# A change to a kernel

A Trainium2 kernel in raw Bass. Each change is traced through the code before it is run; then its result is given, and at the end why.

## The inputs

From the reference program:

~~~python
D_MODEL = 1024
BATCH = 1
SEQ = 256
DEPTH = 1
GRID_W = 64
HEAD_DIM = 64
NA_HEADS = 8
NA_WIN_H = 8
NA_WIN_W = 16
GQA_HEADS = 8
GQA_KV_HEADS = 2
Q_BLOCK = 128
ROPE_THETA = 10000.0
PEER_HEADS = 8
PEER_NKEYS = 128
PEER_EXPERTS = PEER_NKEYS * PEER_NKEYS
PEER_QDIM = 256
PEER_HALF = PEER_QDIM // 2
PEER_TOPK = 16
PEER_CHUNK = 128
EPS = 1e-6
NA_WIDTH = NA_HEADS * HEAD_DIM
GQA_Q_WIDTH = GQA_HEADS * HEAD_DIM
GQA_KV_WIDTH = GQA_KV_HEADS * HEAD_DIM
IN_SPLITS = (NA_WIDTH, NA_WIDTH, NA_WIDTH, GQA_Q_WIDTH, GQA_KV_WIDTH, GQA_KV_WIDTH, D_MODEL, D_MODEL)
IN_WIDTH = sum(IN_SPLITS)
IN_SPLIT_POINTS = tuple(int(p) for p in np.cumsum(IN_SPLITS)[:-1])
GDN_HEADS = 4
GDN_DK = 128
GDN_DV = 128
HG_HEADS = 4
HG_DK = 128
HG_DV = 128
GDN_QK = GDN_HEADS * GDN_DK
GDN_V = GDN_HEADS * GDN_DV
HG_K = HG_HEADS * HG_DK
HG_V = HG_HEADS * HG_DV
D_MIX = GDN_V + HG_V
D_IN = 2 * GDN_QK + 2 * GDN_V + 2 * GDN_HEADS + 2 * HG_K + 2 * HG_V
CONV_K = 4
CHUNK = 64
N_EXPERTS = 64
def setup_inputs(seed=0):
    out = dict(first_inputs(seed))
    for name, value in second_inputs(seed + 1).items():
        if name != "x":
            out[name + "_2"] = value
    return out
def setup_inputs(seed=0):
    import zlib
    import numpy as np
    out = dict(_drawn_inputs(seed))
    spreads = {}
    factors = {'norm1_w_2': 3.744,
     'gdn_norm_w_2': 34.458,
     'hg_lb_2': 8.0,
     'hg_norm_w_2': 28.356,
     'final_norm_w_2': 8.798,
     'norm2_w_2': 8.0,
     'router_bias_2': 7.302}
    for name, (base, spread) in spreads.items():
        noise = np.random.default_rng([zlib.crc32(name.encode()), seed]).standard_normal(out[name].shape)
        drawn = base * np.exp(spread * noise) if base else spread * noise
        out[name] = jnp.asarray(drawn.astype(out[name].dtype))
    for name, factor in factors.items():
        out[name] = (out[name] * factor).astype(out[name].dtype)
    return out
~~~

## The kernel

This version passes the check below. Parts that the changes do not touch are left out, as marked.

~~~python
from contextlib import ExitStack
import numpy as np
import concourse.bass as bass
from concourse import mybir
F32 = mybir.dt.float32
F32R = mybir.dt.float32r
U32 = mybir.dt.uint32
I32 = mybir.dt.int32
BF16 = mybir.dt.bfloat16
ALU = mybir.AluOpType
ACT = mybir.ActivationFunctionType
AX = mybir.AxisListType.X
P = 128
SLOT = 2048
NS = 4
# ... lines 16 to 18 left out
PASSES = ((0, 0), (0, 1), (1, 0))
# ... lines 20 to 22 left out
ROWS = [("n1", 1024), ("n2", 1024), ("qn", 64), ("kn", 64), ("nf", 1024), ("n1b", 1024), ("gdn", 128), ("hg", 512), ("n2b", 1024),
        ("rb", 64), ("fin", 1024)]
def offsets(spec):
    at, out = 0, {}
    for name, n in spec:
        out[name] = (at, n)
        at += n
    return out, at
# ... lines 31 to 37 stand in the diff
             "tl exp": ("best exp", 5), "dt exp": ("best exp", 6), "o root": ("rope root", 3), "h root": ("gates", 4), "h made": ("w_in ev v", 7),
             "folded": ("best", 4), "lists back": ("mod back", 16), "vt": ("qp", 8),
             "shared act": ("c act", 1), "h mm": ("scores", 32), "v turned": ("weights turned", 32),
             "gates turned": ("yk turned", 4), "kk": ("merge mm", 8), "g out": ("out mm", 4), "sums": ("key mm", 8),
             "logits": ("mod mm", 8), "lmk": ("max", 32), "lb": ("yk", 4),
             "x back": ("x kept", 16), "gates block 0": ("spilled 0", 128), "gates block 1": ("spilled 1", 128),
             "choices": ("rope turned", 3), "sig": ("w_in ev a", 10), "turned choices": ("mod", 8), "quad": ("yt", 4), "quad mm": ("values", 32),
# ... lines 45 to 50 left out
        return CONTINUES[name][1] if name in CONTINUES else 0
# ... lines 52 to 56 left out
class Own:
    def __init__(self, eng, sems, name, count=()):
        self.e, self.sems, self.name, self.count, self.at = eng, sems, name, dict(count), None
    def step(self, inst, signal=None):
        signal = signal or self.name
        self.count[signal] = self.count.get(signal, 0) + 1
        inst.then_inc(self.sems(signal), 1)
        self.at = (signal, self.count[signal])
    def last(self):
        if self.at:
            self.wait_ge(*self.at)
    def wait_ge(self, signal, value):
        self.e.wait_ge(self.sems(signal), self.sems.base(signal) + value)
    def pass_fence(self):
        self.last()
        self.e.sem_inc(self.sems("fence"), 1)
    def fence(self, n, others):
        self.last()
        self.e.sem_inc(self.sems("fence"), 1)
        self.e.wait_ge(self.sems("fence"), n)
class Arena:
    def __init__(self, t, size):
        self.t, self.size, self.at = t, size, 0
# ... lines 80 to 91 left out
def program(nc, I, out):
    ctx = ExitStack()
    with ctx:
# ... lines 95 to 104 left out
        def place_pairs(stack, n):
            return (stack.enter_context(nc.sbuf_tensor(f"htr{n}", [P, 2, 8, 256], F32R)),
                    stack.enter_context(nc.sbuf_tensor(f"wr{n}", [P, 4, 2, 1024], F32R)))
        SCRATCH = 12288
        whole = ExitStack()
        big = whole.enter_context(nc.sbuf_tensor("big", [P, SIZE], F32))
# ... lines 111 to 119 left out
        with ExitStack() as pairs:
            pairs.enter_context(nc.sbuf_tensor("lead", [P, MOD_AT], F32))
            XP = pairs.enter_context(nc.sbuf_tensor("xp", [P, 2, 2048], F32R))
            pairs.enter_context(nc.sbuf_tensor("lead2", [P, PAIRS_AT - MOD_AT - 4096], F32))
            XL = pairs.enter_context(nc.sbuf_tensor("xl", [P, 2048], F32R))
            PR1 = pairs.enter_context(nc.sbuf_tensor("pr1", [P, 2, 256], F32R))
        ctx.enter_context(nc.sbuf_tensor("big_start", [P, CUT], F32))
        WX = ctx.enter_context(nc.sbuf_tensor("wx", [P, 3, 2, 1024], F32R))
        XR = ctx.enter_context(nc.sbuf_tensor("xr", [P, 2, 1024], F32R))
        PR = ctx.enter_context(nc.sbuf_tensor("pr", [P, 2, 256], F32R))
        HTR2, WR2 = place_pairs(ctx, 2)
        mem = Arena(big, SIZE)
        ring = mem(NS, SLOT)
        X = mem(2, 1024)
# ... lines 134 to 138 left out
        MOD = mem(6144)
# ... lines 140 to 146 left out
        def row(name):
            a, n = RO[name]
            return I["rows"][0:1, a:a + n].to_broadcast([P, n])
        def bc(a, shape):
            return a.to_broadcast(shape)
        ident, ones, eps, iota = const("ident"), const("ones"), const("eps"), const("iota")
# ... lines 153 to 156 left out
        units, at = [], {}
# ... lines 158 to 209 left out
        before = len(units)
        slots = list(units)
# ... lines 212 to 218 left out
        dense = units + [(src, ("flag", 1)) for src, _ in slots[before:before + NS]]
# ... lines 220 to 236 left out
        def bank(b):
            return ps[:, b, :]
# ... lines 239 to 242 left out
        def roots_A(A, call, src, junk, gate):
            for t in range(2):
                if gate:
                    A.wait_ge(gate[0], gate[1] + t * gate[2])
                A.last()
                A.step(A.e.activation(junk, src[:, t, :], ACT.Square, accum_out=SC[:, t:t + 1]))
                A.last()
                A.step(A.e.activation(SC[:, t:t + 1], SC[:, t:t + 1], ACT.Sqrt, bias=eps, scale=1.0 / 1024), "root")
        def scaled_V(V, call, t, dst, src, gain, signal=None):
            V.wait_ge("root", 2 * call + t + 1)
            V.step(V.e.reciprocal(SC[:, t:t + 1], SC[:, t:t + 1]))
            V.last()
            V.step(V.e.scalar_tensor_tensor(out=dst, in0=src, scalar=SC[:, t:t + 1], in1=gain, op0=ALU.mult,
                                            op1=ALU.mult), signal)
# ... lines 257 to 265 left out
        def turn_A(A, call, pairs):
            for t in range(2):
                for q in range(2):
                    A.wait_ge("turned", 4 * call + 2 * t + q + 1)
                    A.step(A.e.activation(pairs[:, 0, 4 * q:4 * q + 4, half_(t)], tiles(2 * t + q, 4), ACT.Copy), "turn hi")
        def turn_whole_A(A, call, whole, pair=None):
            for t in range(2):
                for q in range(2):
                    A.wait_ge("turned", 4 * call + 2 * t + q + 1)
# ... lines 275 to 277 left out
        def turn_V(V, pair, pairs):
            for t in range(2):
                for q in range(2):
                    cs, ns = slice(4 * q, 4 * q + 4), slice(t * 128, (t + 1) * 128)
                    V.wait_ge("turn hi", 4 * pair + 2 * t + q + 1)
# ... lines 283 to 294 left out
        def split_V(V, WR, name, j):
            u, n = LIN[name] + j, at[(name, j)]
            landed(V, n)
            for i in range(2):
                V.wait_ge("lin hi", 2 * u + i + 1)
# ... lines 300 to 316 left out
        mem.at = base0
# ... lines 318 to 320 left out
        mem.at = base0
# ... lines 322 to 333 left out
        mem.at = mark2 + 4864
# ... lines 335 to 337 left out
        mem.at = mark2 + 7936
# ... lines 339 to 347 left out
        def first_G(G):
            G.step(G.e.memset(MOD0, 0.0))
            G.last()
            G.e.dma_start(MOD0[0:1, :], I["b_ada"][:, 0:4096]).then_inc(s("b_ada"), 16)
            G.wait_ge("empty", 1)
            G.e.dma_start(lists.rearrange("(p e) o -> p (e o)", e=64), EMPTY.bitcast(U32)).then_inc(s("emptied"), 16)
        def first_A(A):
            A.e.dma_start(CST, I["consts"]).then_inc(s("const"), 16)
            A.e.dma_start(NR0, row("n1")).then_inc(s("row n"), 16)
            A.e.dma_start(VEC, I["vecs"]).then_inc(s("vec"), 16)
# ... lines 358 to 364 left out
        def first_V(V):
# ... lines 366 to 368 left out
            V.wait_ge("row n", 16)
# ... lines 370 to 383 left out
        def w_in_A(A):
            A.e.dma_start(BIAS, I["na_bias"]).then_inc(s("bias"), 16)
            A.e.dma_start(RW[:, 0:64], row("qn")).then_inc(s("row rope"), 16)
            A.e.dma_start(RW[:, 64:128], row("kn")).then_inc(s("row rope"), 16)
# ... lines 388 to 424 left out
        def squares_V(V, hs, signal=None):
# ... lines 426 to 429 left out
        def rope_V(V):
            V.wait_ge("rope root", 1)
            V.wait_ge("row rope", 32)
# ... lines 433 to 467 left out
        def rope_A(A, n):
            A.wait_ge("rope turned", 2 * n + 1)
            A.step(A.e.activation(QT[:, :, n * 128:(n + 1) * 128], tiles(7, 4), ACT.Copy, scale=0.125),
                   "rope root")
        def rope_keys_V(V):
            V.wait_ge("rope turned", 2)
# ... lines 474 to 504 left out
        def split_half_V(V, j, h):
            landed(V, at[("w_in", j)])
            V.wait_ge("lin hi", 2 * j + h + 1)
# ... lines 508 to 513 left out
        def mod_A(A, n):
            A.wait_ge("mod mm", n + 1)
# ... lines 516 to 521 left out
        mem.at = mark2
# ... lines 523 to 535 left out
        def attend_T(T):
            T.wait_ge("w_in ev a", 2)
            T.wait_ge("w_in ev v", 2)
            for i in range(NW_ + 4):
                if i < NW_:
# ... lines 541 to 544 left out
                    else:
                        if i == 16:
                            T.wait_ge("rope root", 3)
# ... lines 548 to 564 left out
                if 3 <= i < NW_ + 3:
# ... lines 566 to 571 left out
                    if j == 8:
                        T.wait_ge("rope root", 3)
# ... lines 574 to 584 left out
                if i == 10:
                    T.wait_ge("w_in ev a", 4)
                    rope_T(T, 2)
                    T.wait_ge("rope root", 2)
                    rope_T(T, 1)
                for n in SUMS_AT.get(i, ()):
                    if n >= 2:
                        T.wait_ge("mod", n - 1)
                    else:
                        T.wait_ge("mod part", 16)
# ... lines 595 to 602 left out
        def attend_A(A):
            A.wait_ge("rope ss", 1)
            A.step(A.e.activation(ss, ss, ACT.Sqrt, bias=eps, scale=1.0 / 64), "rope root")
            for i in range(NW_ + 3):
                if i < NW_:
# ... lines 608 to 610 left out
                    if i >= 4:
                        A.wait_ge("weights turned", i - 3)
                    A.step(A.e.activation(EB[:, i % 4, :], src, ACT.Exp, bias=MX[:, i:i + 1], accum_out=LS[:, i:i + 1]),
                           "exp")
                if 2 <= i <= NW_ + 1 and copied(i - 2)[0] == "et a":
                    j = i - 2
                    A.wait_ge("weights turned", j + 1)
# ... lines 618 to 636 left out
            A.e.dma_start(modrow, MOD0[0:1, :]).then_inc(s("mod stored"), 16)
        def attend_V(V):
            V.wait_ge("bias", 16)
            turning = rope_V(V)
            for i in range(NW_ + 4):
# ... lines 642 to 654 left out
                if 2 <= i <= NW_ + 1 and copied(i - 2)[0] == "et v":
                    j = i - 2
                    V.wait_ge("weights turned", j + 1)
# ... lines 658 to 668 left out
                if 3 <= i < NW_ + 3 and work[i - 3][2] == 7:
# ... lines 670 to 676 left out
                    if g:
                        V.wait_ge("yk turned", g)
# ... lines 679 to 682 left out
                if i >= 4 and work[i - 4][2] == 7:
                    kind, t, h = work[i - 4]
                    g = (i - 4) // 8
                    V.wait_ge("yk turned", g + 1)
                    V.step(V.e.tensor_copy(YT[:, kind, :, t * 128:(t + 1) * 128], tiles(6 + g % 2, 4)), "yt")
        SK = big[:, SK_AT:SK_AT + 2048].rearrange("p (a b) -> p a b", a=16)
        def merge_T(T):
            T.wait_ge("yt", 4)
            T.wait_ge("mod", 8)
# ... lines 692 to 729 left out
        def merge_A(A):
            A.step(A.e.activation(SM[:, 180:181], eps, ACT.Sqrt))
            A.wait_ge("yt", 4)
            A.e.dma_start(NR1, row("n2")).then_inc(s("row n2"), 16)
            A.e.dma_start(SK, I["subkeys"].rearrange("p (a b) -> p a b", a=16)).then_inc(s("subkeys"), 16)
# ... lines 735 to 737 left out
        mem.at = base
# ... lines 739 to 741 left out
        mem.at = base0
# ... lines 743 to 752 left out
        mem.at = base0 + (NA - SHIFT) * 256 - 9984
# ... lines 754 to 781 left out
        def best16(V, rows):
# ... lines 783 to 787 left out
            for n, (sc, s2, v0, v1, i0, i1) in enumerate(rows):
                V.wait_ge(firsts[0], firsts[1] - len(rows) + n + 1)
# ... lines 790 to 795 left out
            for n, (sc, s2, v0, v1, i0, i1) in enumerate(rows):
                V.wait_ge(less[0], less[1] - len(rows) + n + 1)
# ... lines 798 to 800 left out
            for n, (sc, s2, v0, v1, i0, i1) in enumerate(rows):
                V.wait_ge(seconds[0], seconds[1] - len(rows) + n + 1)
# ... lines 803 to 927 left out
        mem.at = base
        SH1, SC1, G1, SH2, SC2, G2 = [MOD[:, i * 1024:(i + 1) * 1024] for i in range(6)]
# ... lines 930 to 933 left out
        mem.at = SIZE - 2048
# ... lines 935 to 1134 left out
        mem.at = base
# ... lines 1136 to 1152 left out
        mem.at = SIZE - 2048
# ... lines 1154 to 1165 left out
        w8 = vec("w8").rearrange("p (k n) -> p k n", k=8)
# ... lines 1167 to 1171 left out
        def w_in2_T(T):
            for j in range(16):
# ... lines 1174 to 1203 left out
                if j == 14:
                    T.wait_ge("mod part", 24)
# ... lines 1206 to 1210 left out
        def w_in2_A(A):
            A.wait_ge("mod 2 zero", 1)
            A.e.dma_start(MOD2[0:1, :], I["b_ada"][:, 4096:6144]).then_inc(s("b_ada 2"), 16)
            A.e.dma_start(RWG[:, 0:128], row("gdn")).then_inc(s("row gdn"), 16)
            A.e.dma_start(RWG[:, 128:640], row("hg")).then_inc(s("row gdn"), 16)
            A.wait_ge("lb diff", 1)
# ... lines 1217 to 1219 left out
            for j in range(16):
# ... lines 1221 to 1226 left out
                if j == 15:
                    delta_ahead_A(A)
                    for n in range(4):
                        A.wait_ge("mod tail", n + 1)
                        A.step(A.e.activation(MOD[:, 4096 + n * 512:4096 + (n + 1) * 512], bank(n), ACT.Copy), "mod kept")
                A.wait_ge("lin mm", LIN["w_in2"] + j + 1)
                if j < 6:
                    A.step(A.e.activation(RAW[:, 2 * j:2 * j + 2, 3:259], p, ACT.Copy), "w_in2 ev a")
                    if j == 1:
                        A.wait_ge("decay raw", 1)
# ... lines 1237 to 1264 left out
                if j in (6, 7):
                    for n in (2 * j - 12, 2 * j - 11):
                        A.wait_ge("spread", n + 1)
                        dst = (BROW, GROW)[n // 2]
                        A.step(A.e.activation(dst[:, :, half_(n % 2)], heads(bank(1 + n % 3)), ACT.Copy), "spread ev")
                if j == 9:
                    A.wait_ge("lb", 1)
# ... lines 1272 to 1277 left out
        def w_in2_V(V):
            lb = vec("lb")
            cw = vec("conv").rearrange("p (c k) -> p c k", k=4)
            def diagonal(n, values, gain):
                if n >= 2:
                    V.wait_ge("spread", n - 1)
                V.step(V.e.tensor_tensor(DIAG[:, n % 2, :, :], bc(gain.unsqueeze(1), [P, 4, 128]),
                                         bc(values, [P, 4, 128]), ALU.mult), "diagonal")
            def scaled(n):
                w, t = (n - 4) // 2, n % 2
                o = QKV[:, 4 * w:4 * w + 4, half_(t)]
                V.wait_ge("spread", n + 1)
# ... lines 1290 to 1296 left out
            V.wait_ge("lb exp", 1)
# ... lines 1298 to 1303 left out
            V.step(V.e.tensor_scalar(OML, LBV, -1.0, 1.0, ALU.mult, ALU.add), "lb")
            for j in range(16):
# ... lines 1306 to 1319 left out
                if j == 0:
                    V.wait_ge("w8 mm", 1)
                    V.step(V.e.tensor_tensor(GLOG, raw8[:, :, 4:8], bc(vec("dt").unsqueeze(1), [P, 2, 4]), ALU.add),
                           "decay raw")
                if j == 4:
                    V.wait_ge("decay log", 1)
# ... lines 1326 to 1387 left out
        def forget_T(T):
# ... lines 1389 to 1407 left out
            T.wait_ge("h kb", 1)
# ... lines 1409 to 1428 left out
        def forget_V(V):
            lf = LF.rearrange("p h n -> p (h n)")
            def decays(k):
# ... lines 1432 to 1474 left out
            V.wait_ge("h tail", 1)
            V.step(V.e.tensor_copy(H_KT, bank(6)), "h kt")
            yield
            V.wait_ge("h tail", 2)
# ... lines 1479 to 1485 left out
            V.wait_ge("h root", 1)
# ... lines 1487 to 1507 left out
        def fold_G(G):
            G.wait_ge("row gdn", 32)
# ... lines 1510 to 1518 left out
        mem.at = mark3
# ... lines 1520 to 1545 left out
        def delta_ahead_V(V, n):
            if n == 0:
                V.wait_ge("spread ev", 4)
# ... lines 1549 to 1556 left out
            else:
                V.wait_ge("g eg", 1)
                V.wait_ge("g kb", 1)
# ... lines 1560 to 1564 left out
        def delta_T(T):
            other = forget_T(T)
            T.wait_ge("lengths", 4)
            T.wait_ge("g kb", 1)
            for i, rhs in enumerate((KBT, QN)):
# ... lines 1570 to 1575 left out
                if i == 0:
                    T.wait_ge("conv act", 12)
                    T.wait_ge("mod kept", 4)
# ... lines 1579 to 1658 left out
        def normed_V(V, t):
            V.wait_ge("o root", t + 1)
# ... lines 1661 to 1666 left out
        def delta_A(A):
            other = forget_A(A)
            for q in range(3):
                A.wait_ge("v turned", q + 1)
# ... lines 1671 to 1754 left out
        mem.at = mark3
        MT = mem(2, 2, 256)
        def back_A(A):
            A.e.dma_start(RWM[:, 0:1024], row("n2b")).then_inc(s("row r"), 16)
            A.e.dma_start(RWM[:, 1024:1088], row("rb")).then_inc(s("row r"), 16)
# ... lines 1760 to 1765 left out
        def back_V(V):
            turn_V(V, 3, HTR1)
            for j in range(4):
# ... lines 1769 to 1776 left out
                if j == 0:
                    V.wait_ge("row r", 32)
# ... lines 1779 to 1792 left out
        mem.size = CUT
        mem.at = base
        PM = mem(2, 64)
# ... lines 1796 to 1798 left out
        GK = mem(2, 8)
        GTT = mem(256)
        GT = mem(2, 64)
        RK = mem(2, 64)
        FLAG = mem(1)
        FLI = mem(1).bitcast(I32)
        HT = mem(8, 256)
        WRT = mem(8, 64)
        mem_branch = mem.at
        ROUT = mem(2, 1024)
# ... lines 1809 to 1831 left out
        def router_A(A):
            A.e.dma_start(WRT, I["router"].rearrange("p (k n) -> p k n", k=8)).then_inc(s("router"), 16)
# ... lines 1834 to 1841 left out
            A.wait_ge("shared up", 1)
# ... lines 1843 to 1875 left out
        def router_V(V):
# ... lines 1877 to 1931 left out
            V.wait_ge("token hi", 1)
# ... lines 1933 to 1943 left out
            V.wait_ge("shared up", 1)
            V.step(V.e.tensor_tensor(SHH, SHS, tiles(7), ALU.mult), "shared hid")
            V.wait_ge("gates turned", 1)
# ... lines 1947 to 1958 left out
        def shared_A(A):
            for t in range(2):
                for c in range(2):
                    A.wait_ge("shared down", 2 * t + c + 1)
# ... lines 1963 to 1982 left out
        mem_ways = mem_branch + 2048
        mem.at = mem_ways
        SL = mem(2, 256)
        HD = mem(2, 256)
        YB = mem(3, 1024)
        YL = (HT.rearrange("p k n -> p (k n)").rearrange("p (t d) -> p t d", t=2), MOD[:, 0:2048].rearrange("p (t d) -> p t d", t=2),
# ... lines 1989 to 1996 stand in the diff
            half = XP[:, x, :] if pair % 2 == 0 else XL[:, :] if x else XR_FLAT
            return half.rearrange("p (k e n) -> p k e n", k=8, e=2)
        def picked_quarter(r, x):
            k = 2 * (r % 4)
            return picked(r // 4, x)[:, k:k + 2, :, :].rearrange("p k e n -> p (k e n)")
        def quarters(e_):
            r = 2 * e_ + 4
            return (r, r + 1) if r < 128 else ()
        def first_half(e_):
            return 6 * e_ - 2 if e_ else 0
        def down_half(e_):
            return first_half(e_ + 1) + (4 if e_ < 63 else 0)
        def way(n):
            w = n % NW
            return WR2[:, w, :, :] if w < 4 else WX[:, w - 4, :, :]
# ... lines 2012 to 2018 left out
        def halves_A(A, lo, hi):
            for n in range(lo, min(hi, 384)):
                landed(A, half_unit[n][0])
                if n >= NW:
                    A.wait_ge("m half", n - NW + 1)
                A.step(A.e.activation(way(n)[:, 0, :], half_src(n), ACT.Copy), "m hi")
        def halves_V(V, lo, hi):
            for n in range(lo, min(hi, 384)):
                landed(V, half_unit[n][0])
                V.wait_ge("m hi", n + 1)
                V.step(V.e.tensor_tensor(way(n)[:, 1, :], half_src(n), way(n)[:, 0, :].bitcast(F32), ALU.subtract),
                       "m lo")
        def slots_T(T):
            def pick(r):
                pair = r // 4
                T.wait_ge("one row", 4 * pair + 4)
                if r >= 2:
                    T.wait_ge("xr lo", r - 1)
                for j in range(2):
                    k = 2 * (r % 4) + j
                    for i, (x, t) in enumerate(((0, 0), (1, 0), (0, 1), (1, 1))):
                        inst = T.e.matmul(bank(3 + r % 2)[:, j * 256:(j + 1) * 256],
                                          HT_TOKENS[:, x, t, k * 128:(k + 1) * 128], CHOICE[pair % 2][:, t, :],
                                          start=i == 0, stop=i == 3)
                T.step(inst, "pick")
            def up(e_):
                T.wait_ge("xr lo", 4 * (e_ // 2) + 4)
                if e_ >= 2:
                    T.wait_ge("hd", e_ - 1)
                else:
                    T.wait_ge("shared out", e_ + 3)
                for h in range(4):
                    n = first_half(e_) + h
                    T.wait_ge("m lo", n + 1)
                    for k in range(2):
                        c = 2 * h + k
                        for i, (x, y) in enumerate(PASSES):
                            inst = T.e.matmul(bank(e_ % 2), picked(e_ // 2, x)[:, c, e_ % 2, :],
                                              way(n)[:, y, k * 512:(k + 1) * 512], start=c == 0 and i == 0,
                                              stop=c == 7 and i == 2)
                    T.step(inst, "m half")
            def turn_hidden(e_):
                T.wait_ge("hd", e_ + 1)
                if e_ >= 2:
                    T.wait_ge("hx lo", e_ - 1)
# ... lines 2064 to 2067 left out
            def down(e_):
                T.wait_ge("hx lo", e_ + 1)
                if e_:
                    T.wait_ge("yb", 2 * e_)
                for k in range(2):
                    n = down_half(e_) + k
                    T.wait_ge("m lo", n + 1)
                    for i, (x, y) in enumerate(PASSES):
                        for c in range(2):
                            inst = T.e.matmul(bank(5 + c), HGR[:, e_ % 2, x, k * 128:(k + 1) * 128],
# ... lines 2078 to 2096 stand in the diff
                A.wait_ge("rank added", k - 2)
            A.e.dma_start(YL[k % 3], yv[k]).then_inc(s(f"rank {k % 3}"), 16)
        def rank_V(V, k):
            V.wait_ge(f"rank {k % 3}", 16 * (k // 3 + 1))
            if k == 0:
                V.wait_ge("shared out", 4)
            V.last()
            for t in range(2):
                V.step(V.e.scalar_tensor_tensor(out=ROUT[:, t, :], in0=YL[k % 3][:, t, :], scalar=GK[:, t, k:k + 1],
                                                in1=ROUT[:, t, :], op0=ALU.mult, op1=ALU.add),
                       "rank added" if t else None)
        def slots_A(A):
            def chosen(r):
                A.wait_ge("pick", r + 1)
                if r >= 8:
                    A.wait_ge("m half", first_half(2 * (r // 4) - 3) + 4)
                A.step(A.e.activation(picked_quarter(r, 0), bank(3 + r % 2), ACT.Copy), "xr hi")
# ... lines 2114 to 2127 stand in the diff
                        A.wait_ge("m half", down_half(i - 3) + 2)
                    A.step(A.e.activation(HGR[:, (i - 1) % 2, 0, :], bank(2 if i % 2 else 7)[:, 0:256], ACT.Copy),
                           "hx hi")
                if i + 1 < 64:
                    n = first_half(i) + 4 + AHEAD
                    halves_A(A, n, n + (1 if i else 0))
                    for r in quarters(i):
                        chosen(r)
                if i:
                    n = down_half(i - 1) + AHEAD
                    halves_A(A, n + (0 if i == 63 else 1), n + 2)
                    A.wait_ge("m half", down_half(i - 1) + 2)
                    if i > 3:
                        A.wait_ge(f"scatter {(i - 1) % 3}", 16 * ((i - 1) // 3))
                    for c in range(2):
# ... lines 2143 to 2163 stand in the diff
                V.step(V.e.tensor_tensor(picked_quarter(r, 1), bank(3 + r % 2), picked_quarter(r, 0).bitcast(F32),
                                         ALU.subtract), "xr lo")
# ... lines 2166 to 2179 stand in the diff
                                             HGR[:, (i - 1) % 2, 0, :].bitcast(F32), ALU.subtract), "hx lo")
                if i + 1 < 64:
                    n = first_half(i) + 4 + AHEAD
                    halves_V(V, n, n + (1 if i else 0))
                    for r in quarters(i):
                        chosen(r)
                if i:
                    n = down_half(i - 1) + AHEAD
# ... lines 2188 to 2198 stand in the diff
                if pair >= 2:
                    G.wait_ge("pick", 4 * pair - 4)
                for t in range(2):
                    G.step(G.e.tensor_scalar(CHOICE[pair % 2][:, t, e_ % 2 * 128:(e_ % 2 + 1) * 128], iota,
                                             PM[:, t, e_:e_ + 1], None, ALU.is_equal), "one row")
            def enter(t, j):
                G.e.indirect_dma_start(lists, bass.IndirectOffsetOnAxis(ap=ADDRESS[:, t, j:j + 1], axis=0),
                                       ROWNO[:, t, j:j + 1], None).then_inc(s("entered"), 16)
# ... lines 2207 to 2212 stand in the diff
            choice(4)
            choice(5)
            for j in range(8):
# ... lines 2216 to 2226 stand in the diff
                    G.e.indirect_dma_start(ys, bass.IndirectOffsetOnAxis(ap=SI[:, e_:e_ + 1], axis=0),
                                           YB[:, e_ % 3, :], None, bounds_check=2047,
                                           oob_is_err=False).then_inc(s(f"scatter {e_ % 3}"), 16)
        mem.at = mem_ways
# ... lines 2231 to 2236 stand in the diff
                if e_ < 64:
                    na, nb = dense_at[("wgu", e_, 0)], dense_at[("wgu", e_, 1)]
                    landed(T, na)
                    landed(T, nb)
                    for g in range(2):
                        if e_ >= 2:
# ... lines 2243 to 2250 left out
                if e_:
# ... lines 2252 to 2255 left out
                    w = placed(n).rearrange("p (k n) -> p k n", k=2)
                    for t in range(2):
                        for c in range(2):
                            for k in range(2):
                                inst = T.e.matmul(bank(2 * t + c), HDD[:, i % 2, k, t * 128:(t + 1) * 128],
# ... lines 2261 to 2274 stand in the diff
                V.wait_ge("d act", e_ + 1)
                V.wait_ge("d up", 2 * e_ + 2)
                if e_ >= 2:
                    V.wait_ge("d down", e_ - 1)
                V.step(V.e.tensor_tensor(hd, SLD[:, e_ % 2, :, :], tiles(5 + 2 * (e_ % 2)), ALU.mult), "d gated")
                V.wait_ge(f"gate rows {q % 2}", 16 * (q // 2 + 1))
                V.last()
                V.step(V.e.tensor_tensor(hd, hd, bc(GX[:, q % 2, e_ % 4, :].unsqueeze(1), [P, 2, 256]), ALU.mult),
                       "d hid")
            V.wait_ge("d down", 64)
            for t in range(2):
# ... lines 2286 to 2292 stand in the diff
                if q >= 2:
                    G.wait_ge("d hid", 4 * (q - 1))
# ... lines 2295 to 2320 stand in the diff
        @block.sync
        def _(eng):
            S = Own(eng, s, "sync")
            S.e.dma_start(X, I["x"].rearrange("(t p) d -> p t d", p=P)).then_inc(s("x"), 16)
            S.wait_ge("x", 16)
            stream(S, slots, 0, before + NS)
# ... lines 2327 to 2355 left out
        def _(eng):
# ... lines 2357 to 2363 left out
            peer_V(V)
            between_V(V)
            w_in2_V(V)
            delta_V(V)
            back_V(V)
# ... lines 2369 to 2378 stand in the diff
            first_A(A)
            w_in_A(A)
            A.pass_fence()
            attend_A(A)
            merge_A(A)
            keys_A(A)
            peer_A(A)
            between_A(A)
            w_in2_A(A)
            delta_A(A)
            back_A(A)
            router_A(A)
# ... lines 2391 to 2400 stand in the diff
            first_G(G)
            keys_G(G)
            peer_G(G)
            fold_G(G)
            delta_G(G)
            G.wait_ge("fence", 33)
# ... lines 2407 to 2436 left out
    put("iota", np.tile(np.arange(P, dtype=np.float32), (P, 1)))
# ... lines 2438 to 2495 left out
def kernel(**inputs):
# ... lines 2497 to 2501 left out
    arrays, I = {}, {}
    for name, a in layout({k: _np.asarray(v) for k, v in inputs.items()}).items():
        a = _np.ascontiguousarray(a)
        arrays[f"in_{name}"] = a
        I[name] = nc.dram_tensor(f"in_{name}", a.shape, _mybir.dt.from_np(a.dtype), kind="ExternalInput").ap()
# ... lines 2507 to 2510 left out
~~~

## The check

Each version is built for the chip and then run in the instruction-level simulator with its race detector on. The run must end, and the outputs must be finite and agree with the reference within bounds. A version can fail by a data race, a semaphore race, a deadlock, NaN or inf, wrong values, a read of memory that it has not written, or a refusal by the build. The simulator fills memory that was never written with NaN and refuses most reads of bytes that still belong to an earlier tile. The race detector takes semaphore waits and drains, with what follows from them, as order. Queue order serves between TensorE's matmuls and transposes, except in the row-tile case below; on another engine it does not order a compute instruction's write after an earlier compute instruction's read, whatever the distance. It also counts as data races, when nothing orders them, two engines on one PSUM bank and 32-partition quadrant, reads included; two matmuls from different row tiles of one tiling mode into one bank and quadrant; and two Pool instructions in which different Q7 cores both read or both write the same 16 partitions, the cores being counted from each operand's start partition. A wait on an engine's compute instruction covers its earlier compute instructions. Most reads of SBUF or PSUM bytes last written under another tensor's name are refused, padding included.

## Change 1, to the kernel above

~~~diff
--- before.py
+++ after.py
@@ -31,7 +31,9 @@
 CO, CN = offsets(CONSTS)
 VO, VN = offsets(VECS)
 RO, RN = offsets(ROWS)
-CONTINUES = {"g kb": ("decay raw", 1), "at": ("lb diff", 1), "mod kept": ("decay log", 1),
+CONTINUES = {"weighted": ("decays", 1), "spread kept": ("mod 2 zero", 1), "choice spread": ("w8 mm", 1),
+             "last down": ("mod tail", 4), "rows filled": ("emptied", 16),
+             "g kb": ("decay raw", 1), "at": ("lb diff", 1), "mod kept": ("decay log", 1),
              "row rope": ("row n", 16), "row n2": ("row n", 48), "row nf": ("row n", 64), "row gdn": ("row n", 96),
              "row r": ("x", 16), "row fin": ("row n", 128), "subkeys": ("bias", 16),
              "router": ("bias", 32), "h exp": ("exp", 32), "xx": ("et a", 24), "lb exp": ("best exp", 4),
@@ -1989,8 +1991,22 @@
               MOD[:, 2048:4096].rearrange("p (t d) -> p t d", t=2))
         assert mem.at <= PAIRS_AT
         assert mem.at <= CUT
+        SHARE = WRT.rearrange("p k n -> p (k n)")[:, 0:256].rearrange("p (t n) -> p t n", t=2)
+        SHARE_T = WRT.rearrange("p k n -> p (k n)")[:, 256:512]
+        HLAST = XP[:, :, 0:512]
         NW, AHEAD = 7, 5
         HT_TOKENS = HTR2.rearrange("p a k n -> p a (k n)").rearrange("p a (t d) -> p a t d", t=2)
+        ROWS_OUT, RWF, JK5 = YL[2], YB[:, 0, :], YB[:, 1, :]
+        def leave_A(A, rows, junk):
+            roots_A(A, 5, X, junk, ("summed", 1, 1))
+            for t in range(2):
+                A.wait_ge("normed", t + 1)
+                A.e.dma_start(out[t * 128:(t + 1) * 128, :], rows[:, t, :]).then_inc(s("out"), 16)
+            A.wait_ge("out", 32)
+        def normed_out_V(V, rows):
+            V.wait_ge("row fin", 16)
+            for t in range(2):
+                scaled_V(V, 5, t, rows[:, t, :], X[:, t, :], RWF, "normed")
         XR_FLAT = XR.rearrange("p x n -> p (x n)")
         CHOICE = (PR, PR1)
         def picked(pair, x):
@@ -2078,19 +2094,44 @@
                                               way(n)[:, y, c * 512:(c + 1) * 512], start=k == 0 and i == 0,
                                               stop=k == 1 and i == 2)
                     T.step(inst, "m half")
+            def last_hidden():
+                T.wait_ge("hd", 64)
+                T.wait_ge("spread kept", 1)
+                T.wait_ge("hx lo", 62)
+                for k in range(2):
+                    inst = T.e.matmul(bank(7)[:, k * 256:(k + 1) * 256], HD[:, 1, k * 128:(k + 1) * 128], SHARE_T,
+                                      start=True, stop=True)
+                T.step(inst, "hidden turned")
+            def last_down():
+                T.wait_ge("hx lo", 64)
+                T.wait_ge("yb", 126)
+                T.wait_ge("m lo", down_half(63) + 2)
+                for t in range(2):
+                    for k in range(2):
+                        for i, (x, y) in enumerate(PASSES):
+                            for c in range(2):
+                                inst = T.e.matmul(bank((5, 3)[t] + c), HLAST[:, x, k * 256 + t * 128:k * 256 + t * 128 + 128],
+                                                  way(down_half(63) + k)[:, y, c * 512:(c + 1) * 512],
+                                                  start=k == 0 and i == 0, stop=k == 1 and i == 2)
+                    T.step(inst, "last down")
             for r in range(4):
                 pick(r)
-            for i in range(65):
-                if i < 64:
-                    up(i)
+            for i in range(64):
+                up(i)
                 if i:
                     turn_hidden(i - 1)
-                if i < 64:
-                    for r in quarters(i):
-                        pick(r)
+                for r in quarters(i):
+                    pick(r)
                 if i:
                     down(i - 1)
-            T.fence(36, 3)
+                if i == 62:
+                    T.wait_ge("weighted", 1)
+                    T.wait_ge("xr lo", 128)
+                    for t in range(2):
+                        inst = T.e.transpose(bank(3)[:, t * 128:(t + 1) * 128], SHARE[:, t, :], ident)
+                    T.step(inst, "choice spread")
+            last_hidden()
+            last_down()
         yv = ys.rearrange("(t p k) d -> k p t d", p=P, k=8)
         def rank_A(A, k):
             if k >= 3:
@@ -2114,14 +2155,13 @@
             for r in range(4):
                 chosen(r)
             halves_A(A, 4, AHEAD)
-            for i in range(65):
-                if i < 64:
-                    n = first_half(i) + AHEAD
-                    halves_A(A, n, n + 4)
-                    A.wait_ge("m half", first_half(i) + 4)
-                    if i >= 2:
-                        A.wait_ge("hd", i - 1)
-                    A.step(A.e.activation(SL[:, i % 2, :], bank(i % 2)[:, 0:256], ACT.Silu), "sl")
+            for i in range(64):
+                n = first_half(i) + AHEAD
+                halves_A(A, n, n + 4)
+                A.wait_ge("m half", first_half(i) + 4)
+                if i >= 2:
+                    A.wait_ge("hd", i - 1)
+                A.step(A.e.activation(SL[:, i % 2, :], bank(i % 2)[:, 0:256], ACT.Silu), "sl")
                 if i:
                     A.wait_ge("hidden turned", i)
                     if i >= 3:
@@ -2143,21 +2183,28 @@
                         A.step(A.e.activation(YB[:, (i - 1) % 3, c * 512:(c + 1) * 512], bank(5 + c), ACT.Copy), "yb")
                 if i >= 60:
                     rank_A(A, i - 60)
-            for k in range(5, 8):
-                e_ = 56 + k
+            A.wait_ge("hidden turned", 64)
+            A.step(A.e.activation(HLAST[:, 0, :], bank(7), ACT.Copy), "hx hi")
+            for k in range(4, 8):
+                e_ = min(56 + k, 62)
                 A.wait_ge(f"scatter {e_ % 3}", 16 * (e_ // 3 + 1))
+                if k == 5:
+                    A.e.dma_start(RWF, row("fin")).then_inc(s("row fin"), 16)
                 rank_A(A, k)
-            A.fence(36, 3)
-        RANKED = HT.rearrange("p k n -> p (k n)")[:, 0:1024].rearrange("p (t k e) -> p t k e", t=2, k=8)
+            leave_A(A, ROWS_OUT, JK5)
+        RANKED = HT.rearrange("p k n -> p (k n)")[:, 0:1008].rearrange("p (t k e) -> p t k e", t=2, k=8)
         def shares_V(V, n):
             V.last()
             if n == 0:
-                V.step(V.e.tensor_tensor(RANKED, bc(iota[:, 0:8].unsqueeze(1).unsqueeze(3), [P, 2, 8, 64]),
-                                         bc(RK.unsqueeze(2), [P, 2, 8, 64]), ALU.is_equal))
+                V.step(V.e.tensor_tensor(RANKED, bc(iota[:, 0:8].unsqueeze(1).unsqueeze(3), [P, 2, 8, 63]),
+                                         bc(RK[:, :, 0:63].unsqueeze(2), [P, 2, 8, 63]), ALU.is_equal))
             elif n == 1:
-                V.step(V.e.tensor_tensor(RANKED, RANKED, bc(GT.unsqueeze(2), [P, 2, 8, 64]), ALU.mult))
+                V.step(V.e.tensor_tensor(RANKED, RANKED, bc(GT[:, :, 0:63].unsqueeze(2), [P, 2, 8, 63]), ALU.mult))
             else:
                 V.step(V.e.tensor_reduce(GK, RANKED, AX, ALU.add))
+                for t in range(2):
+                    V.step(V.e.tensor_scalar(SHARE[:, t, :], iota, PM[:, t, 63:64], GT[:, t, 63:64], ALU.is_equal, ALU.mult),
+                           "weighted" if t else None)
         def slots_V(V):
             def chosen(r):
                 V.wait_ge("xr hi", r + 1)
@@ -2166,14 +2213,13 @@
             for r in range(4):
                 chosen(r)
             halves_V(V, 4, AHEAD)
-            for i in range(65):
-                if i < 64:
-                    n = first_half(i) + AHEAD
-                    halves_V(V, n, n + 4)
-                    V.wait_ge("sl", i + 1)
-                    if i >= 2:
-                        V.wait_ge("hidden turned", i - 1)
-                    V.step(V.e.tensor_tensor(HD[:, i % 2, :], SL[:, i % 2, :], bank(i % 2)[:, 256:512], ALU.mult), "hd")
+            for i in range(64):
+                n = first_half(i) + AHEAD
+                halves_V(V, n, n + 4)
+                V.wait_ge("sl", i + 1)
+                if i >= 2:
+                    V.wait_ge("hidden turned", i - 1)
+                V.step(V.e.tensor_tensor(HD[:, i % 2, :], SL[:, i % 2, :], bank(i % 2)[:, 256:512], ALU.mult), "hd")
                 if i:
                     V.wait_ge("hx hi", i)
                     V.step(V.e.tensor_tensor(HGR[:, (i - 1) % 2, 1, :], bank(2 if i % 2 else 7)[:, 0:256],
@@ -2188,11 +2234,32 @@
                     halves_V(V, n + (0 if i == 63 else 1), n + 2)
                 if 8 <= i < 11:
                     shares_V(V, i - 8)
+                if i == 62:
+                    V.wait_ge("choice spread", 1)
+                    V.step(V.e.tensor_copy(SHARE_T, bank(3)[:, 0:256]), "spread kept")
                 if i >= 61:
                     rank_V(V, i - 61)
-            for k in range(4, 8):
+            V.wait_ge("hx hi", 64)
+            V.step(V.e.tensor_tensor(HLAST[:, 1, :], bank(7), HLAST[:, 0, :].bitcast(F32), ALU.subtract), "hx lo")
+            for k in range(3, 6):
                 rank_V(V, k)
-            V.fence(36, 3)
+            V.wait_ge("rank 0", 48)
+            V.wait_ge("rank 1", 48)
+            for t in range(2):
+                for k in (6, 7):
+                    V.last()
+                    V.step(V.e.scalar_tensor_tensor(out=ROUT[:, t, :], in0=YL[k % 3][:, t, :], scalar=GK[:, t, k:k + 1],
+                                                    in1=ROUT[:, t, :], op0=ALU.mult, op1=ALU.add))
+                V.wait_ge("last down", t + 1)
+                V.last()
+                for c in range(2):
+                    o = ROUT[:, t, c * 512:(c + 1) * 512]
+                    V.step(V.e.tensor_tensor(o, o, bank((5, 3)[t] + c), ALU.add))
+                V.last()
+                V.step(V.e.tensor_tensor(ROUT[:, t, :], ROUT[:, t, :], G2, ALU.mult))
+                V.last()
+                V.step(V.e.tensor_tensor(X[:, t, :], X[:, t, :], ROUT[:, t, :], ALU.add), "summed")
+            normed_out_V(V, ROWS_OUT)
         def slots_G(G):
             def choice(e_):
                 pair = e_ // 2
@@ -2207,6 +2274,7 @@
             for e_ in range(4):
                 choice(e_)
             G.wait_ge("emptied", 16)
+            G.e.dma_start(yv[7], I["x"].rearrange("(t p) d -> p t d", p=P)).then_inc(s("rows filled"), 16)
             G.wait_ge("listed", 2)
             for j in range(8):
                 enter(0, j)
@@ -2216,11 +2284,12 @@
                 enter(1, j)
             G.wait_ge("entered", 256)
             G.e.dma_start(SI, lists.rearrange("(p e) o -> p (e o)", e=64)).then_inc(s("lists back"), 16)
-            for i in range(65):
+            for i in range(64):
                 if 2 <= i < 60:
                     choice(i + 4)
                 if i == 1:
                     G.wait_ge("lists back", 16)
+                    G.wait_ge("rows filled", 16)
                 if i:
                     e_ = i - 1
                     G.wait_ge("yb", 2 * e_ + 2)
@@ -2231,6 +2300,8 @@
         GX = mem(2, 4, 256)
         SLD = mem(2, 2, 256)
         HDD = mem(2, 2, 256)
+        XM = YL[2]
+        JKD = YL[1][:, 0, :]
         def dense_T(T):
             T.wait_ge("shared out", 4)
             for e_ in range(65):
@@ -2261,14 +2332,15 @@
                                                   w[:, k, c * 512:(c + 1) * 512], start=i == 0 and k == 0,
                                                   stop=i == 63 and k == 1)
                     T.step(inst, "d down")
-            T.fence(36, 3)
         def dense_A(A):
             for e_ in range(64):
                 A.wait_ge("d up", 2 * e_ + 1)
                 if e_ >= 2:
                     A.wait_ge("d gated", e_ - 1)
                 A.step(A.e.activation(SLD[:, e_ % 2, :, :], tiles(4 + 2 * (e_ % 2)), ACT.Silu), "d act")
-            A.fence(36, 3)
+            A.wait_ge("summed", 2)
+            A.e.dma_start(RWF, row("fin")).then_inc(s("row fin"), 16)
+            leave_A(A, XM, JKD)
         def dense_V(V):
             for e_ in range(64):
                 hd, q = HDD[:, e_ % 2, :, :], e_ // 4
@@ -2286,7 +2358,12 @@
                 for c in range(2):
                     o = ROUT[:, t, c * 512:(c + 1) * 512]
                     V.step(V.e.tensor_tensor(o, o, bank(2 * t + c), ALU.add))
-            V.fence(36, 3)
+            V.last()
+            for t in range(2):
+                V.step(V.e.tensor_tensor(XM[:, t, :], ROUT[:, t, :], G2, ALU.mult))
+                V.last()
+                V.step(V.e.tensor_tensor(X[:, t, :], X[:, t, :], XM[:, t, :], ALU.add), "summed")
+            normed_out_V(V, XM)
         def dense_G(G):
             G.wait_ge("gates stored", 16)
             for q in range(16):
@@ -2295,26 +2372,6 @@
                 G.e.dma_start(GX[:, q % 2, :, :],
                               gscratch[4 * q:4 * q + 4, :].unsqueeze(0).to_broadcast([P, 4, 256])
                               ).then_inc(s(f"gate rows {q % 2}"), 16)
-        mem.at = mem_ways
-        XM = mem(2, 1024)
-        RWF = mem(1024)
-        JK5 = mem(1024)
-        def final_A(A):
-            A.e.dma_start(RWF, row("fin")).then_inc(s("row fin"), 16)
-            roots_A(A, 5, X, JK5, ("summed", 1, 1))
-            for t in range(2):
-                A.wait_ge("normed", t + 1)
-                A.e.dma_start(out[t * 128:(t + 1) * 128, :], XM[:, t, :]).then_inc(s("out"), 16)
-            A.wait_ge("out", 32)
-        def final_V(V):
-            V.last()
-            for t in range(2):
-                V.step(V.e.tensor_tensor(XM[:, t, :], ROUT[:, t, :], G2, ALU.mult))
-                V.last()
-                V.step(V.e.tensor_tensor(X[:, t, :], X[:, t, :], XM[:, t, :], ALU.add), "summed")
-            V.wait_ge("row fin", 16)
-            for t in range(2):
-                scaled_V(V, 5, t, XM[:, t, :], X[:, t, :], RWF, "normed")
         def taken(eng):
             return eng.value_load(FLI[0:1, 0:1], min_val=0, max_val=1) == 0
         block = ctx.enter_context(nc.Block())
@@ -2369,10 +2426,9 @@
             router_V(V)
             shared_V(V)
             with eng.If(taken(eng)):
-                slots_V(Own(eng, s, "vector slots", {"m lo": 4}))
+                slots_V(Own(eng, s, "vector ways", {"m lo": 4}))
             with eng.Else():
-                dense_V(Own(eng, s, "vector dense"))
-            final_V(V)
+                dense_V(Own(eng, s, "vector ways"))
         @block.scalar
         def _(eng):
             A = Own(eng, s, "scalar")
@@ -2391,10 +2447,9 @@
             shared_A(A)
             A.wait_ge("flag", 1)
             with eng.If(taken(eng)):
-                slots_A(Own(eng, s, "scalar slots", {"m hi": 4}))
+                slots_A(Own(eng, s, "scalar ways", {"m hi": 4, "root": 10}))
             with eng.Else():
-                dense_A(Own(eng, s, "scalar dense"))
-            final_A(A)
+                dense_A(Own(eng, s, "scalar ways", {"root": 10}))
         @block.gpsimd
         def _(eng):
             G = Own(eng, s, "pool")
~~~

### Trace

1. Hunks in order.
- CONTINUES: five signals chained onto older semaphores ("weighted", "spread kept", "choice spread", "last down", "rows filled").
- Placement: SHARE and SHARE_T in WRT, `HLAST = XP[:, :, 0:512]`, ROWS_OUT = YL[2], RWF and JK5 = YB[0] and YB[1]; new leave_A and normed_out_V.
- slots_T: 64 trips, a transpose into bank 3 at i=62, last_hidden into bank 7, last_down into banks 5, 6, 3, 4; fence 36 gone.
- slots_A: 64 trips, "hx hi" into HLAST, ranks 4 to 7, the leaving part.
- shares_V: 63 experts in RANKED, SHARE made.
- slots_V: 64 trips, "spread kept", "hx lo" into HLAST, ranks 3 to 5, then the merged tail.
- slots_G: `yv[7]` prefilled from x, 64 trips.
- Dense: fences gone, the tail moved in.
- Old final_A and final_V removed; Own names and root counts changed.

2. Is the prefill ordered before the scatters? G waits `"emptied", 16`, issues "rows filled", and waits for it at i=1, before the first scatter of e_=0. With base 16 that wait is for 32. Expert 63 is no longer scattered; its rank 7 row then holds x, finite, and GK sums only 0:63, so its weight there is zero. This closes if ranks follow expert order, which the reads at expert 56+k already demand.

3. Trip counts. quarters(61) gives r = 126 and 127, the last picks, so `"xr lo", 128` at i=62 can be met from V's trip 61. down(61) uses halves 374 and 375; V makes 375 to 378 early in trip 62. The last trip, i=63, makes 381 to 383 from first_half(63)+5 = 381. down_half(63) is 382, so last_down uses halves 382 and 383, with m lo 384. V's wait for "choice spread" in trip 62 follows everything down(61) needs from V. No cycle appears.

4. Banks. The transpose takes bank 3 after xr lo 128, hence after A's and V's reads of it. last_hidden takes bank 7 after hx lo 62, which covers expert 61 (i=62 is even, bank 7). last_down takes banks 5 and 6 after yb 126 (63 experts times two), and banks 3 and 4 after spread kept and xr lo 128. The two start=True matmuls in bank 7 clear only bits; the Trainium skill's PSUM page says data stay. Banks close.

5. SHARE. It is written at trip 10, with "weighted" on t=1; T waits for it. RANKED holds 2·8·63 = 1008 words, which matches its slice. In last_hidden both operands are fp32 with 128 slots on the partitions; the output is 128 by 256 twice, a whole bank. Closed.

6. Who else owns the bytes of HLAST? XP is laid by `pairs.enter_context(nc.sbuf_tensor("lead", [P, MOD_AT], F32))` and then 4096 words. `MOD = mem(6144)` stands in big, and YL[1] = `MOD[:, 0:2048]`, YL[2] = `MOD[:, 2048:4096]`. The definition of MOD_AT is left out; the name and the 4096-word size put XP on MOD's first four chunks, leaving G2 at 5120. The old schedule agrees: the last pair in XP is 30, read by up(60) and up(61), and A loads YL[1] at i=61 only after `A.wait_ge("m half", first_half(i) + 4)`. On that reading HLAST[:, 0, :] lies in YL[1], t=0, and HLAST[:, 1, :] in YL[2], t=0.

7. Are the earlier loads finished when HLAST is written? Rank 1 is read by V in trip 62, before hd 64, which T waits for before "hidden turned" 64. A's hx hi over YL[1] is therefore safe. Rank 2 is read by V at the end of trip 63, then V writes HLAST[:, 1, :] over the same words after waiting only for hx hi 64. That signal comes from hd 64, earlier than rank_V(2) in V's program, so no wait covers that read. Since a write after an earlier read on VectorE is not ordered by queue, this is a further doubt.

8. Are the later loads held until last_down has read HLAST? After hx hi, A enters k=4: `A.wait_ge(f"scatter {e_ % 3}", ...)` is scatter 0 at 16·21, and rank_A(4) waits for "rank added" 2, that is ranks 0 and 1. Then `A.e.dma_start(YL[k % 3], yv[k])` writes YL[1]. T meanwhile needs `T.wait_ge("hx lo", 64)` and reads HLAST[:, 0, :] and V's hx lo reads it too. A waits for neither "hx lo" nor "last down" there. The next, rank_A(5), waits for scatter 61 and "rank added" 3, which is rank_V(2), before hx lo; its DMA into YL[2] is unordered with hx lo's write and with last_down's reads. Nor does A even wait for its own hx hi before the DMA: queue issue is not completion. The questions stay open, and lead to unordered accesses to the same SBUF words.

9. Remaining tail. RWF over YB[0] loads at k=5 after scatter 60; JK5 over YB[1] follows scatter 61. "rank 0" and "rank 1" at 48 match k = 0,3,6 and 1,4,7. ROWS_OUT is written after the root wait, behind rank 5. leave_A waits on "summed" 1 and 2, then "out" 32. In the dense branch RWF overlays GX but loads after summed 2. These hold.

10. Weighing. Deadlock, bank sharing and the prefill close. The overlay of HLAST with YL[1] and YL[2] does not: the rank 4 and rank 5 loads have no wait behind the final expert's hidden activations. Everything hangs on MOD_AT being MOD's start, which the sizes and the old schedule support. The detector should meet the SBUF race first; reads of bytes last written under another name, or wrong values, would come after it. The forecast is a data race.

Verdict before the run: it fails with a data race (chance of passing: 22 in 100).

### Result

The version failed with a data race.

~~~text
RaceCondition: Single-core race (core 0)
WRITE(big) without proper synchronization with prior op WRITE(xp) which is Activation instruction #1701, but this WRITE is only synchronized with Activation instructions through #1697. The current op is SDMA packets on HWDGE queue of Activation (qActDynamicHW) engines 0,1,2,3,4,5,6,7,8,9,10,11,12,13,14,15 (#22 on engine 0).
Prior Instruction I-27904 : ACT Activation wait:S[s_hidden_turned]>=64 out=[dt.float32r@xp_set:[[4096, 128], [1, 512]]] in=[dt.float32@ps_set+3584:[[4096, 128], [1, 512]], 0, 1, 0] func=ActivationFunctionType.Copy  update:S[s_hx_hi]++1
Current Instruction I-27907 : ACT DMACopy wait:S[s_rank_added]>=2 out=[dt.float32@big_set+12878:[[39880, 128], [1024, 2], [1, 1024]]] in=[dt.float32@yscratch_set+4096:[[8192, 128], [1048576, 2], [1, 1024]]] queue=qActDynamicHW mode=Copy oob_is_err=True cce_op=AluOpType.bypass single_packet=False ant_dge_precooked=True  update:S[s_rank_1]+=16
~~~

## Trying a fix

Step 8 found it: I-27904, Activation #1701, writes HLAST[:, 0, :]; I-27907 loads rank 4 over it at big word 12878, ordered only through #1697. HLAST needs words outside YL. XR serves: its last reader, up(63), precedes "hidden turned" 64, and YL[2] is freed too.

~~~diff
--- before.py
+++ after.py
@@ -1994,5 +1994,5 @@
         SHARE = WRT.rearrange("p k n -> p (k n)")[:, 0:256].rearrange("p (t n) -> p t n", t=2)
         SHARE_T = WRT.rearrange("p k n -> p (k n)")[:, 256:512]
-        HLAST = XP[:, :, 0:512]
+        HLAST = XR[:, :, 0:512]
         NW, AHEAD = 7, 5
         HT_TOKENS = HTR2.rearrange("p a k n -> p a (k n)").rearrange("p a (t d) -> p a t d", t=2)
~~~

XR has the same dtype and leading shape and lies outside the rank buffers. Pair 31 is its last content; A's wait for "hidden turned" 64 follows up(63) and, through "xr lo" 128, the V reads. V writes its half after "hx hi" 64, and last_down reads after "hx lo" 64. Counts and space stay the same. A use of XR in a left-out line, or a second fault in the merged tail, remains the risk. Chance of passing: 85 in 100.

The patched version passed the check.

The run confirms that moving `HLAST` to XR removes the reported race and that no second fault stops the simulated run; the version was not run on a chip. The patch cures the fault with one changed line, adds no wait and gives up no part of the change. It also takes `HLAST` off `YL[2]`, so no other place needs mending. That the `YL[2]` conflicts were races too is read from the code, since no run reported them.

## Why change 1 failed

The deciding rule is the check's, which takes semaphore waits and drains as order: a DMA issued by Activation over words which that engine wrote earlier needs a drain, or a wait on that write or on work that is ordered after it. The Trainium skill's PSUM page agrees that a sequencer waits only for dispatch of prior instructions, not completion.

Before the change, expert 63 went through HGR like the others, so a rank load met only words of XP whose last pair had been read. A chip could be harmed: the load can replace the activations before the matmuls read them (not run).

The trace in hindsight. Steps 6 and 8 decided it, and the overlap and the missing waits that they found hold. Step 6 inferred the left-out MOD_AT from names and sizes; the message settles the overlap, since the checker treats the write in `big` and the one in `xp` as conflicting. Step 7's second fault, `hx lo` overwriting words that rank 2's accumulate has just read on VectorE, stands in the failing code but is not named by the message; the patched version lacks it, because XR is no rank buffer. The same holds for step 8's rank 5 load into `YL[2]`.

To carry over. When a new buffer is laid over an old one, list every later write into those words under either name, DMAs included, and check that waits or drains, direct or through other engines, order each after the new buffer's write and its readers, including work on the DMA's own issuing engine.
